# Weight-chunk order for the input projection, and the pacing of the high/low weight splits

A Trainium2 kernel in Tile, reviewed for correctness before it was run.

## The reference

~~~python
import jax, jax.numpy as jnp
from jax import lax
import numpy as np
D_MODEL = 1024
BATCH = 1
SEQ = 256
DEPTH = 2
ATTN_WIDTH = D_MODEL // 2
ATTN_HEAD_DIM = 64
ATTN_HEADS = ATTN_WIDTH // ATTN_HEAD_DIM
MOBA_BLOCK = 256
MOBA_TOPK = 3
Q_CHUNK = 128
SSD_INNER = D_MODEL // 2
SSD_HEAD_DIM = 64
SSD_HEADS = SSD_INNER // SSD_HEAD_DIM
SSD_GROUPS = 2
SSD_STATE = 128
SSD_CONV = 4
SSD_CHUNK = 256
SSD_CONV_CH = SSD_INNER + 2 * SSD_GROUPS * SSD_STATE
IN_COLS = 3 * ATTN_WIDTH + SSD_INNER + SSD_CONV_CH + SSD_HEADS
MIX_WIDTH = ATTN_WIDTH + SSD_INNER
CONF_KERNEL = 31
FFN_HIDDEN = -(-8 * D_MODEL // (3 * 256)) * 256
N_EVEN = (DEPTH + 1) // 2
N_ODD = DEPTH // 2
DN_ALPHA = (2 * DEPTH) ** 0.25
DN_BETA = (8 * DEPTH) ** -0.25
LN_EPS = 1e-5
RMS_EPS = 1e-5
kernel_name = 'moba_mamba2_conformer_deepnorm_hybrid'
def layer_norm(x, g, b):
    xf = x.astype(jnp.float32)
    mu = xf.mean(-1, keepdims=True)
    var = jnp.square(xf - mu).mean(-1, keepdims=True)
    y = (xf - mu) * lax.rsqrt(var + LN_EPS) * g.astype(jnp.float32) + b.astype(jnp.float32)
    return y.astype(x.dtype)
def pad_seq(x, mult, axis=1):
    p = (-x.shape[axis]) % mult
    if p == 0:
        return x
    pads = [(0, 0)] * x.ndim
    pads[axis] = (0, p)
    return jnp.pad(x, pads)
def causal_depthwise_conv(x, w, b):
    k_w, ch = w.shape
    y = lax.conv_general_dilated(x, w[:, None, :].astype(x.dtype), window_strides=(1,),
                                 padding=[(k_w - 1, 0)],
                                 dimension_numbers=('NWC', 'WIO', 'NWC'),
                                 feature_group_count=ch)
    return y + b
def alibi_slopes(n):
    return 2.0 ** (-8.0 * jnp.arange(1, n + 1, dtype=jnp.float32) / n)
def moba_attention(q, k, v):
    bsz, seq, heads, dh = q.shape
    n_blk = -(-seq // MOBA_BLOCK)
    n_sel = min(MOBA_TOPK, max(n_blk - 1, 1))
    n_qc = seq // Q_CHUNK
    k_blk = pad_seq(k, MOBA_BLOCK).transpose(0, 2, 1, 3).reshape(bsz, heads, n_blk, MOBA_BLOCK, dh)
    v_blk = pad_seq(v, MOBA_BLOCK).transpose(0, 2, 1, 3).reshape(bsz, heads, n_blk, MOBA_BLOCK, dh)
    k_mean = k_blk.mean(axis=3)
    q_ch = q.transpose(0, 2, 1, 3).reshape(bsz, heads, n_qc, Q_CHUNK, dh)
    slopes = alibi_slopes(heads)
    scale = dh ** -0.5
    h_idx = jnp.arange(heads)[:, None, None]
    blk_ids = jnp.arange(n_blk)
    in_blk = jnp.arange(MOBA_BLOCK)
    def one_chunk(n):
        b = n // n_qc
        c = n % n_qc
        qi = q_ch[b, :, c]
        kb, vb, km = k_blk[b], v_blk[b], k_mean[b]
        q_start = c * Q_CHUNK
        own = q_start // MOBA_BLOCK
        q_pos = q_start + jnp.arange(Q_CHUNK)
        gate = jnp.einsum('hqd,hnd->hqn', qi, km).astype(jnp.float32)
        gate = jnp.where(blk_ids < own, gate, -jnp.inf)
        _, sel = lax.top_k(gate, n_sel)
        valid = sel < own
        k_sel = kb[h_idx, sel]
        v_sel = vb[h_idx, sel]
        s_sel = jnp.einsum('hqd,hqkjd->hqkj', qi, k_sel).astype(jnp.float32) * scale
        dist_sel = (q_pos[None, :, None, None] - (sel[..., None] * MOBA_BLOCK + in_blk)).astype(jnp.float32)
        s_sel = jnp.where(valid[..., None], s_sel - slopes[:, None, None, None] * dist_sel, -jnp.inf)
        k_own = kb[:, own]
        v_own = vb[:, own]
        s_own = jnp.einsum('hqd,hjd->hqj', qi, k_own).astype(jnp.float32) * scale
        dist_own = q_pos[:, None] - (own * MOBA_BLOCK + in_blk)[None, :]
        s_own = jnp.where(dist_own >= 0,
                          s_own - slopes[:, None, None] * dist_own.astype(jnp.float32), -jnp.inf)
        scores = jnp.concatenate([s_sel.reshape(heads, Q_CHUNK, n_sel * MOBA_BLOCK), s_own], axis=-1)
        p = jax.nn.softmax(scores, axis=-1).astype(v.dtype)
        p_sel = p[..., :n_sel * MOBA_BLOCK].reshape(heads, Q_CHUNK, n_sel, MOBA_BLOCK)
        p_own = p[..., n_sel * MOBA_BLOCK:]
        return (jnp.einsum('hqkj,hqkjd->hqd', p_sel, v_sel)
                + jnp.einsum('hqj,hjd->hqd', p_own, v_own))
    out = lax.map(one_chunk, jnp.arange(bsz * n_qc))
    return out.reshape(bsz, n_qc, heads, Q_CHUNK, dh).transpose(0, 1, 3, 2, 4).reshape(bsz, seq, heads * dh)
def ssd_chunked_scan(xs, dt, a, bm, cm):
    bsz, seq, heads, hp = xs.shape
    groups, n_st = bm.shape[2], bm.shape[3]
    rep = heads // groups
    L = SSD_CHUNK
    xs_p, dt_p, bm_p, cm_p = [pad_seq(t, L) for t in (xs, dt, bm, cm)]
    n_c = xs_p.shape[1] // L
    x_dt = (xs_p * dt_p[..., None].astype(xs.dtype)).reshape(bsz, n_c, L, groups, rep, hp)
    bm_c = bm_p.reshape(bsz, n_c, L, groups, n_st)
    cm_c = cm_p.reshape(bsz, n_c, L, groups, n_st)
    a_dt = (dt_p * a).reshape(bsz, n_c, L, groups, rep).transpose(0, 3, 4, 1, 2)
    a_cs = jnp.cumsum(a_dt, axis=-1)
    causal = jnp.tril(jnp.ones((L, L), dtype=bool))
    seg = jnp.where(causal, a_cs[..., :, None] - a_cs[..., None, :], -jnp.inf)
    decay_in = jnp.exp(seg).astype(xs.dtype)
    cb = jnp.einsum('bclgn,bcsgn->bgcls', cm_c, bm_c)
    y_diag = jnp.einsum('bgrcls,bcsgrp->bclgrp', cb[:, :, None] * decay_in, x_dt)
    decay_to_end = jnp.exp(a_cs[..., -1:] - a_cs).astype(xs.dtype).transpose(0, 3, 4, 1, 2)
    chunk_states = jnp.einsum('bcsgn,bcsgrp->bcgrpn', bm_c, x_dt * decay_to_end[..., None])
    chunk_decay = jnp.exp(a_cs[..., -1])
    def step(h, inp):
        st, dec = inp
        return h * dec[..., None, None] + st, h
    h0 = jnp.zeros((bsz, groups, rep, hp, n_st), jnp.float32)
    _, h_in = lax.scan(step, h0, (jnp.moveaxis(chunk_states.astype(jnp.float32), 1, 0),
                                  jnp.moveaxis(chunk_decay, -1, 0)))
    decay_from_start = jnp.exp(a_cs).astype(xs.dtype).transpose(0, 3, 4, 1, 2)
    y_off = jnp.einsum('bclgn,cbgrpn->bclgrp', cm_c, h_in.astype(xs.dtype)) * decay_from_start[..., None]
    return (y_diag + y_off).reshape(bsz, n_c * L, heads, hp)[:, :seq]
def gated_rmsnorm(y, z, w):
    g = (y * jax.nn.silu(z)).astype(jnp.float32)
    sh = g.shape
    g = g.reshape(sh[0], sh[1], SSD_GROUPS, -1)
    g = g * lax.rsqrt(jnp.mean(jnp.square(g), axis=-1, keepdims=True) + RMS_EPS)
    return (g.reshape(sh) * w.astype(jnp.float32)).astype(y.dtype)
def moba_ssd_mixer(x, w_in, conv_w, conv_b, dt_bias, a_log, d_skip, norm_w, w_out):
    bsz, seq, _ = x.shape
    h = x @ w_in
    cuts = [ATTN_WIDTH, 2 * ATTN_WIDTH, 3 * ATTN_WIDTH, 3 * ATTN_WIDTH + SSD_INNER,
            3 * ATTN_WIDTH + SSD_INNER + SSD_CONV_CH]
    q, k, v, z, xbc, dt = jnp.split(h, cuts, axis=-1)
    hs = (bsz, seq, ATTN_HEADS, ATTN_HEAD_DIM)
    attn = moba_attention(q.reshape(hs), k.reshape(hs), v.reshape(hs))
    xbc = jax.nn.silu(causal_depthwise_conv(xbc, conv_w, conv_b))
    xs, bm, cm = jnp.split(xbc, [SSD_INNER, SSD_INNER + SSD_GROUPS * SSD_STATE], axis=-1)
    xs = xs.reshape(bsz, seq, SSD_HEADS, SSD_HEAD_DIM)
    bm = bm.reshape(bsz, seq, SSD_GROUPS, SSD_STATE)
    cm = cm.reshape(bsz, seq, SSD_GROUPS, SSD_STATE)
    dt = jax.nn.softplus((dt + dt_bias).astype(jnp.float32))
    a = -jnp.exp(a_log.astype(jnp.float32))
    y = ssd_chunked_scan(xs, dt, a, bm, cm) + xs * d_skip[:, None]
    y = gated_rmsnorm(y.reshape(bsz, seq, SSD_INNER), z, norm_w)
    return jnp.concatenate([attn, y], axis=-1) @ w_out
def conformer_conv_module(x, w_pw1, b_pw1, dw_w, dw_b, ln_g, ln_b, w_pw2, b_pw2):
    h = x @ w_pw1 + b_pw1
    val, gate = jnp.split(h, 2, axis=-1)
    h = val * jax.nn.sigmoid(gate)
    h = causal_depthwise_conv(h, dw_w, dw_b)
    h = jax.nn.silu(layer_norm(h, ln_g, ln_b))
    return h @ w_pw2 + b_pw2
def swiglu_ffn(x, w_gate, w_up, w_down):
    return (jax.nn.silu(x @ w_gate) * (x @ w_up)) @ w_down
def setup_inputs(seed: int = 0) -> dict:
    key = jax.random.key(seed)
    ks = jax.random.split(key, 32)
    f32 = jnp.float32
    def nrm(k, shape, scale):
        return jax.random.normal(k, shape, f32) * scale
    dt_init = jnp.exp(jax.random.uniform(ks[5], (N_EVEN, SSD_HEADS), f32)
                      * (np.log(0.1) - np.log(0.001)) + np.log(0.001))
    inp = {
        'x': nrm(ks[0], (BATCH, SEQ, D_MODEL), 1.0),
        'mix_w_in': nrm(ks[1], (N_EVEN, D_MODEL, IN_COLS), D_MODEL ** -0.5),
        'ssd_conv_w': nrm(ks[2], (N_EVEN, SSD_CONV, SSD_CONV_CH), SSD_CONV ** -0.5),
        'ssd_conv_b': nrm(ks[3], (N_EVEN, SSD_CONV_CH), 0.02),
        'ssd_dt_bias': dt_init + jnp.log(-jnp.expm1(-dt_init)),
        'ssd_a_log': jnp.log(jax.random.uniform(ks[6], (N_EVEN, SSD_HEADS), f32, 1.0, 16.0)),
        'ssd_d': 1.0 + nrm(ks[7], (N_EVEN, SSD_HEADS), 0.02),
        'ssd_norm_w': 1.0 + nrm(ks[8], (N_EVEN, SSD_INNER), 0.02),
        'mix_w_out': nrm(ks[9], (N_EVEN, MIX_WIDTH, D_MODEL), MIX_WIDTH ** -0.5 * DN_BETA),
        'conv_w_pw1': nrm(ks[10], (N_ODD, D_MODEL, 2 * D_MODEL), D_MODEL ** -0.5),
        'conv_b_pw1': nrm(ks[11], (N_ODD, 2 * D_MODEL), 0.02),
        'conv_dw_w': nrm(ks[12], (N_ODD, CONF_KERNEL, D_MODEL), CONF_KERNEL ** -0.5),
        'conv_dw_b': nrm(ks[13], (N_ODD, D_MODEL), 0.02),
        'conv_ln_g': 1.0 + nrm(ks[14], (N_ODD, D_MODEL), 0.02),
        'conv_ln_b': nrm(ks[15], (N_ODD, D_MODEL), 0.02),
        'conv_w_pw2': nrm(ks[16], (N_ODD, D_MODEL, D_MODEL), D_MODEL ** -0.5 * DN_BETA),
        'conv_b_pw2': nrm(ks[17], (N_ODD, D_MODEL), 0.02),
        'ffn_w_gate': nrm(ks[18], (DEPTH, D_MODEL, FFN_HIDDEN), D_MODEL ** -0.5),
        'ffn_w_up': nrm(ks[19], (DEPTH, D_MODEL, FFN_HIDDEN), D_MODEL ** -0.5),
        'ffn_w_down': nrm(ks[20], (DEPTH, FFN_HIDDEN, D_MODEL), FFN_HIDDEN ** -0.5 * DN_BETA),
        'ln_mix_g': 1.0 + nrm(ks[21], (DEPTH, D_MODEL), 0.02),
        'ln_mix_b': nrm(ks[22], (DEPTH, D_MODEL), 0.02),
        'ln_ffn_g': 1.0 + nrm(ks[23], (DEPTH, D_MODEL), 0.02),
        'ln_ffn_b': nrm(ks[24], (DEPTH, D_MODEL), 0.02),
    }
    return inp
def reference(x, mix_w_in, ssd_conv_w, ssd_conv_b, ssd_dt_bias, ssd_a_log, ssd_d, ssd_norm_w,
              mix_w_out, conv_w_pw1, conv_b_pw1, conv_dw_w, conv_dw_b, conv_ln_g, conv_ln_b,
              conv_w_pw2, conv_b_pw2, ffn_w_gate, ffn_w_up, ffn_w_down,
              ln_mix_g, ln_mix_b, ln_ffn_g, ln_ffn_b):
    for layer in range(DEPTH):
        j = layer // 2
        if layer % 2 == 0:
            mixed = moba_ssd_mixer(x, mix_w_in[j], ssd_conv_w[j], ssd_conv_b[j], ssd_dt_bias[j],
                                   ssd_a_log[j], ssd_d[j], ssd_norm_w[j], mix_w_out[j])
        else:
            mixed = conformer_conv_module(x, conv_w_pw1[j], conv_b_pw1[j], conv_dw_w[j], conv_dw_b[j],
                                          conv_ln_g[j], conv_ln_b[j], conv_w_pw2[j], conv_b_pw2[j])
        x = layer_norm(DN_ALPHA * x + mixed, ln_mix_g[layer], ln_mix_b[layer])
        x = layer_norm(DN_ALPHA * x + swiglu_ffn(x, ffn_w_gate[layer], ffn_w_up[layer], ffn_w_down[layer]),
                       ln_ffn_g[layer], ln_ffn_b[layer])
    return x
_first_inputs = setup_inputs
def setup_inputs(seed=0):
    import zlib
    import numpy as np
    out = dict(_first_inputs(seed))
    spreads = {}
    factors = {'ssd_conv_b': 8.0,
     'ssd_d': 8.0,
     'ssd_norm_w': 8.0,
     'conv_b_pw1': 8.0,
     'conv_dw_b': 6.031,
     'conv_ln_g': 8.0,
     'conv_ln_b': 8.0,
     'conv_b_pw2': 4.056}
    for name, (base, spread) in spreads.items():
        noise = np.random.default_rng([zlib.crc32(name.encode()), seed]).standard_normal(out[name].shape)
        drawn = base * np.exp(spread * noise) if base else spread * noise
        out[name] = __import__('jax').numpy.asarray(drawn.astype(out[name].dtype))
    for name, factor in factors.items():
        out[name] = (out[name] * factor).astype(out[name].dtype)
    return out
_narrow_inputs = setup_inputs
def setup_inputs(seed=0):
    out = dict(_narrow_inputs(seed))
    wider = {'ssd_d': 3.98, 'ssd_norm_w': 3.65, 'conv_ln_g': 3.54, 'conv_ln_b': 3.55}
    for name, times in wider.items():
        mean = out[name].mean()
        out[name] = (mean + times * (out[name] - mean)).astype(out[name].dtype)
    return out
_drawn_inputs = setup_inputs
def setup_inputs(seed=0):
    import zlib
    import numpy as np
    out = dict(_drawn_inputs(seed))
    spreads = {}
    factors = {}
    for name, (base, spread) in spreads.items():
        noise = np.random.default_rng([zlib.crc32(name.encode()), seed]).standard_normal(out[name].shape)
        drawn = base * np.exp(spread * noise) if base else spread * noise
        out[name] = __import__('jax').numpy.asarray(drawn.astype(out[name].dtype))
    for name, factor in factors.items():
        out[name] = (out[name] * factor).astype(out[name].dtype)
    return out
~~~

## The kernel before

This version gave wrong values:

~~~text
output 0 (1, 256, 1024): relative error 6.380e-02 (under 2e-2 is asked for); farthest at (0, 0, 563): -0.8671905398368835 for -0.33368632197380066
~~~

~~~python
from contextlib import ExitStack
import numpy as np
import concourse.bass as bass
import concourse.tile as tile
from concourse import mybir
from concourse.masks import make_identity
from concourse._compat import with_exitstack
F32 = mybir.dt.float32
F32R = mybir.dt.float32r
AF = mybir.ActivationFunctionType
ALU = mybir.AluOpType
AX = mybir.AxisListType
PSUM = bass.MemoryType.PSUM
P = 128
S = 256
D = 1024
KT = D // P
HID = 2816
NJ = HID // P
CONF = 31
PAD = CONF - 1
ALPHA = 4.0 ** 0.25
EPS = 1e-5
NEG = -1e30
C_CW, C_CB, C_BPW, C_DW, C_DB, C_LG, C_LB, C_WDT = 0, 32, 40, 56, 304, 312, 320, 328
NPRM = 392
R_SSD, NSSD, R_LN, R_BP2 = 0, 536, 536, 536 + 8 * 1024
N_IN, N_OUT, N_FFN, N_PW1, N_PW2 = 12, 4, 33, 8, 4
NCHUNK = N_IN + N_OUT + 2 * N_FFN + N_PW1 + N_PW2
RING = 5
NX = 3
PE_T = [6, 6, 6, 7, 7, 8, 8, 10]
POOL_T = [11, 11, 11, 11, 11, 10, 10, 8]
class Flow:
    def __init__(self, nc, pool, w):
        self.nc, self.pool, self.w = nc, pool, w
        self.raw, self.parts = [], []
        self.steps = 0
        self.pieces = [4, 2, 2] + [2] * (NCHUNK - 3)
        self.todo = [(i, c) for i, n in enumerate(self.pieces) for c in range(n)]
        self.pos = 0
        self.done = 0
        self.tasks = []
        self.n = 0
        self.hold = False
        self.ready = set()
    def load(self, c=None):
        i = len(self.raw) if c is None or c == 0 else len(self.raw) - 1
        if i >= NCHUNK:
            return
        if i == len(self.raw):
            self.raw.append(self.pool.tile([P, 2048], F32, name=f"wr{i}", tag="wr", bufs=3))
        if c is None:
            self.nc.sync.dma_start(self.raw[i], self.w[i])
        else:
            n = 2048 // self.pieces[i]
            self.nc.sync.dma_start(self.raw[i][:, c * n:(c + 1) * n],
                                   self.w[i][:, c * n:(c + 1) * n])
    def split(self):
        nc = self.nc
        i, c = self.todo[self.steps]
        self.steps += 1
        if c == 0:
            while len(self.raw) < min(i + 3, NCHUNK):
                self.load()
            self.parts.append(
                (self.pool.tile([P, 2048], F32R, name=f"wh{i}", tag="wh", bufs=RING),
                 self.pool.tile([P, 2048], F32R, name=f"wl{i}", tag="wl", bufs=RING)))
        n = 2048 // self.pieces[i]
        sl = slice(c * n, (c + 1) * n)
        hi, lo = self.parts[i]
        nc.scalar.activation(hi[:, sl], self.raw[i][:, sl], AF.Copy)
        nc.vector.tensor_sub(lo[:, sl], self.raw[i][:, sl], hi[:, sl])
    def may_split(self):
        return self.steps < len(self.todo) and self.todo[self.steps][0] < self.done + RING
    def next(self):
        i = self.pos
        self.pos += 1
        while self.steps < len(self.todo) and self.todo[self.steps][0] <= i:
            self.split()
        return self.parts[i]
    def free(self, n=1):
        self.done += n
    def add(self, gen, delay=0):
        self.tasks.append([gen, delay])
    def step(self):
        for t in list(self.tasks):
            if t[1] > 0:
                t[1] -= 1
                continue
            try:
                next(t[0])
            except StopIteration:
                self.tasks.remove(t)
    def tick(self):
        self.n += 1
        if not self.hold and self.may_split():
            behind = self.todo[self.steps][0] <= self.pos
            if behind or self.n % 2 == 0:
                self.split()
        self.step()
    def drain(self):
        while self.tasks:
            self.step()
    def until(self, *names):
        while not set(names) <= self.ready:
            self.step()
@with_exitstack
def trunk(ctx: ExitStack, tc: tile.TileContext, w, prm, rows, x, xt, out):
    nc = tc.nc
    act, vec, pe, pool = nc.scalar, nc.vector, nc.tensor, nc.gpsimd
    cp = ctx.enter_context(tc.tile_pool(name="cp", bufs=1))
    wp = ctx.enter_context(tc.tile_pool(name="wp", bufs=1))
    pacc = ctx.enter_context(tc.tile_pool(name="pacc", bufs=4, space=PSUM))
    pgu = ctx.enter_context(tc.tile_pool(name="pgu", bufs=2, space=PSUM))
    pms = ctx.enter_context(tc.tile_pool(name="pms", bufs=2, space=PSUM))
    ctx.enter_context(tc.manual_schedule())
    flow = Flow(nc, wp, w)
    tick = flow.tick
    def acc_bank(name):
        return pacc.tile([P, 512], F32, name=name, tag="acc")
    def acc4(n):
        return [[acc_bank(f"{n}{t}{f}") for f in range(2)] for t in range(2)]
    def misc(name):
        return pms.tile([P, 512], F32, name=name, tag="misc")
    def gu(name):
        return pgu.tile([P, 512], F32, name=name, tag="gu")
    def mm3(o, lh, ll, rh, rl, start, stop):
        pe.matmul(o, lh, rh, start=start, stop=False)
        pe.matmul(o, lh, rl, start=False, stop=False)
        pe.matmul(o, ll, rh, start=False, stop=stop)
    def half(t):
        return slice(t * P, (t + 1) * P)
    def cols(f):
        return slice(f * 512, (f + 1) * 512)
    xh = cp.tile([P, KT, S], F32R, name="xh")
    xl = cp.tile([P, KT, S], F32R, name="xl")
    xtok = cp.tile([P, 2, D], F32, name="xtok")
    prmt = cp.tile([P, NPRM], F32, name="prmt")
    ident = cp.tile([P, P], F32, name="ident")
    make_identity(nc, ident)
    mhalf = cp.tile([P, 4], F32, name="mhalf")
    pool.memset(mhalf, -0.5)
    def rsqrt(dst, src, scale, n):
        t = cp.tile([P, n], F32, name="rs", tag=f"rs{n}", bufs=4)
        if scale == 1.0:
            pool.tensor_scalar(t, src, EPS, None, op0=ALU.add)
        else:
            pool.tensor_scalar(t, src, scale, EPS, op0=ALU.mult, op1=ALU.add)
        pool.tensor_tensor(dst, t, mhalf[:, :n], ALU.pow)
    def ln_rows(i):
        t = cp.tile([P, 2, D], F32, name=f"gb{i}", tag="lngb")
        nc.sync.dma_start(t, rows[R_LN + i * 2 * D:R_LN + (i + 1) * 2 * D]
                          .rearrange("(a d) -> a d", a=2).partition_broadcast(P))
        return t
    class Norm:
        def __init__(self, n, acc, gb, alpha):
            self.n, self.acc, self.gb, self.alpha = n, acc, gb, alpha
            self.st = [cp.tile([P, 2, 6], F32, name=f"st{n}{t}", tag=f"st{t}") for t in range(2)]
            self.mv = [cp.tile([P, 2], F32, name=f"mv{n}{t}", tag=f"mv{t}") for t in range(2)]
            self.rstd = [cp.tile([P, 1], F32, name=f"rd{n}{t}", tag=f"rd{t}") for t in range(2)]
        def sum(self, t, f):
            r = xtok[:, t, cols(f)]
            if self.alpha == 1.0:
                vec.tensor_add(r, self.acc[t][f], r)
            else:
                vec.scalar_tensor_tensor(r, r, self.alpha, self.acc[t][f],
                                         op0=ALU.mult, op1=ALU.add)
            vec.bn_stats(self.st[t][:, f, :], r)
        def stat(self, t):
            vec.bn_aggr(self.mv[t], self.st[t])
            rsqrt(self.rstd[t], self.mv[t][:, 1:2], 1.0, 1)
            for f in range(2):
                r = xtok[:, t, cols(f)]
                vec.scalar_tensor_tensor(r, r, self.mv[t][:, 0:1], self.gb[:, 0, cols(f)],
                                         op0=ALU.subtract, op1=ALU.mult)
        def fin(self, t, f):
            r = xtok[:, t, cols(f)]
            vec.scalar_tensor_tensor(r, r, self.rstd[t], self.gb[:, 1, cols(f)],
                                     op0=ALU.mult, op1=ALU.add)
        def flip(self, t, f):
            ps = misc(f"lt{self.n}{t}{f}")
            for i in range(4):
                pe.transpose(ps[:, half(i)], xtok[:, t, half(4 * f + i)], ident)
            src = ps.rearrange("p (i t) -> p i t", i=4)
            hi, lo = [v[:, 4 * f:4 * f + 4, half(t)] for v in (xh, xl)]
            act.activation(hi, src, AF.Copy)
            return lambda: vec.tensor_sub(lo, src, hi)
    def boundary(n, tail, acc, gb, head, alpha=ALPHA):
        nm = Norm(n, acc, gb, alpha)
        while flow.may_split():
            flow.split()
        flow.hold = True
        tail(0, 0, (0, 1))
        nm.sum(0, 0)
        tail(0, 1, (0, 1))
        nm.sum(0, 1)
        nm.stat(0)
        tail(1, 0, (0, 1))
        nm.fin(0, 0)
        nm.fin(0, 1)
        if head is None:
            for f in range(2):
                nc.sync.dma_start(out[0, half(0), cols(f)], xtok[:, 0, cols(f)])
            nm.sum(1, 0)
            tail(1, 1, (0, 1))
            nm.sum(1, 1)
            nm.stat(1)
            for f in range(2):
                nm.fin(1, f)
                nc.sync.dma_start(out[0, half(1), cols(f)], xtok[:, 1, cols(f)])
            return
        tail(1, 1, (0,))
        lo0 = nm.flip(0, 0)
        nm.sum(1, 0)
        tail(1, 1, (1,))
        flow.free(2)
        lo1 = nm.flip(0, 1)
        lo0()
        lo1()
        nm.sum(1, 1)
        nm.stat(1)
        nm.fin(1, 0)
        nm.fin(1, 1)
        def middle():
            flow.hold = False
            l0 = nm.flip(1, 0)
            l1 = nm.flip(1, 1)
            l0()
            l1()
        head(middle)
    def wstat(name):
        hi, lo = flow.next()
        o = gu(name).rearrange("p (c t) -> p c t", c=2)
        for c in range(2):
            for k in range(KT):
                sl = slice(k * 256 + c * P, k * 256 + (c + 1) * P)
                mm3(o[:, c, :], hi[:, sl], lo[:, sl], xh[:, k, :], xl[:, k, :],
                    k == 0, k == KT - 1)
                if k % 4 == 3:
                    if c == 1 and k == KT - 1:
                        flow.free()
                    tick()
        return o
    def by_halves(name, evac):
        def head(middle):
            ch = [flow.next() for _ in range(NX)]
            for t in range(2):
                banks = [gu(f"{name}{t}{b}") for b in range(2)]
                for i, (hi, lo) in enumerate(ch):
                    o = banks[i % 2][:, (i // 2) * 256:(i // 2) * 256 + 256]
                    for k in range(KT):
                        sl = slice(k * 256, (k + 1) * 256)
                        mm3(o, xh[:, k, half(t)], xl[:, k, half(t)], hi[:, sl], lo[:, sl],
                            k == 0, k == KT - 1)
                        if k == 3:
                            tick()
                    if t == 1:
                        flow.free()
                    flow.add(evac(i, t, o))
                    tick()
                if t == 0:
                    middle()
        return head
    def xstat_out(acc, lh, ll, ks):
        for n, kk in enumerate(ks[:-2]):
            hi, lo = flow.next()
            for j, k in enumerate(kk):
                for t in range(2):
                    for f in range(2):
                        sl = slice(j * 1024 + f * 512, j * 1024 + f * 512 + 512)
                        mm3(acc[t][f], lh[k][:, half(t)], ll[k][:, half(t)], hi[:, sl], lo[:, sl],
                            n == 0 and j == 0, False)
                    if j == 1 and t == 1:
                        flow.free()
                    tick()
        ch = [flow.next() for _ in range(2)]
        def tail(t, f, parts):
            for n in parts:
                hi, lo = ch[n]
                for j, k in enumerate(ks[n - 2]):
                    sl = slice(j * 1024 + f * 512, j * 1024 + f * 512 + 512)
                    mm3(acc[t][f], lh[k][:, half(t)], ll[k][:, half(t)], hi[:, sl], lo[:, sl],
                        False, n == 1 and j == 1)
                tick()
        return tail
    class Ffn:
        def __init__(self, n):
            self.n, self.h = n, {}
        def head(self, scope, middle):
            self.st, self.fp = scope
            by_halves(f"fh{self.n}", self.evac)(middle)
        def tiles(self, j):
            self.h[j] = tuple(self.fp.tile([P, S], F32R, name=f"{a}{self.n}_{j}", tag=a, bufs=7)
                              for a in ("hh", "hl"))
            return self.h[j]
        def evac(self, i, t, o):
            if t == 0:
                self.tiles(i)
            hh, hl = self.h[i]
            sg = self.fp.tile([P, P], F32, name="sgt", tag="sgt", bufs=3)
            act.activation(sg, o[:, :P], AF.Silu)
            vec.tensor_mul(sg, sg, o[:, P:])
            yield
            ps = misc(f"ht{i}{t}")
            pe.transpose(ps[:, :P], sg, ident)
            act.activation(hh[:, half(t)], ps[:, :P], AF.Copy)
            vec.tensor_sub(hl[:, half(t)], ps[:, :P], hh[:, half(t)])
        def side(self, j, o):
            hh, hl = self.tiles(j)
            sg = self.fp.tile([P, S], F32, name="sg", tag="sg", bufs=3)
            h = self.fp.tile([P, S], F32, name="h", tag="h", bufs=3)
            act.activation(sg, o[:, 0, :], AF.Silu)
            yield
            vec.tensor_mul(h, sg, o[:, 1, :])
            act.activation(hh, h, AF.Copy)
            vec.tensor_sub(hl, h, hh)
        def run(self):
            nd = NJ // 2
            acc = None
            for j in range(NX, NJ):
                o = wstat(f"f{self.n}_{j}")
                flow.add(self.side(j, o))
                if j % 2 == 1 and j < NJ - 1:
                    d = (j - 3) // 2
                    if acc is None:
                        acc = acc4(f"fa{self.n}")
                    hi, lo = flow.next()
                    for i in range(2):
                        hh, hl = self.h[2 * d + i]
                        for t in range(2):
                            for f in range(2):
                                sl = slice(i * 1024 + f * 512, i * 1024 + f * 512 + 512)
                                mm3(acc[t][f], hh[:, half(t)], hl[:, half(t)],
                                    hi[:, sl], lo[:, sl], d == 0 and i == 0, False)
                            if i == 1 and t == 1:
                                flow.free()
                            tick()
            flow.drain()
            ch = [flow.next() for _ in range(2)]
            def tail(t, f, parts):
                for n in parts:
                    hi, lo = ch[n]
                    for i in range(2):
                        hh, hl = self.h[2 * (nd - 2 + n) + i]
                        sl = slice(i * 1024 + f * 512, i * 1024 + f * 512 + 512)
                        mm3(acc[t][f], hh[:, half(t)], hl[:, half(t)], hi[:, sl], lo[:, sl],
                            False, n == 1 and i == 1)
                    tick()
            return acc, tail
    l0 = ExitStack()
    lp = l0.enter_context(tc.tile_pool(name="l0", bufs=1))
    def tk(name, dt=F32):
        return lp.tile([P, S], dt, name=name, tag="tk", bufs=16)
    xtr = wp.tile([P, KT, S], F32, name="xtr", tag="wr", bufs=3)
    wdt = lp.tile([P, 64], F32, name="wdt")
    rowt = lp.tile([P, NSSD], F32, name="rowt")
    nc.sync.dma_start(wdt, prm[:, C_WDT:C_WDT + 64])
    xt3 = xt.rearrange("(k p) t -> p k t", p=P)
    pdt = misc("pdt")
    def dt_mm(t, k):
        pe.matmul(pdt[:, t * 8:t * 8 + 8], xtr[:, k, half(t)], wdt[:, 8 * k:8 * k + 8],
                  start=k == 0, stop=k == KT - 1)
    for c in range(4):
        ks = slice(2 * c, 2 * c + 2)
        nc.sync.dma_start(xtr[:, ks, :], xt3[:, ks, :])
        if c:
            flow.load(c - 1)
        act.activation(xh[:, ks, :], xtr[:, ks, :], AF.Copy)
        vec.tensor_sub(xl[:, ks, :], xtr[:, ks, :], xh[:, ks, :])
        for k in range(2 * c, 2 * c + 2):
            dt_mm(0, k)
    flow.load(3)
    flow.load(0)
    nc.sync.dma_start(prmt, prm)
    flow.load(1)
    nc.sync.dma_start(rowt, rows[R_SSD:R_SSD + NSSD].partition_broadcast(P))
    dtb, alog, dsk, nw = rowt[:, 0:8], rowt[:, 8:16], rowt[:, 16:24], rowt[:, 24:536]
    tri = lp.tile([P, 384], F32, name="tri")
    pool.memset(tri, 1.0)
    for c in (0, 256):
        pool.affine_select(tri[:, c:c + P], tri[:, c:c + P], pattern=[[1, P]],
                           compare_op=ALU.is_ge, fill=0.0, base=0, channel_multiplier=-1)
    dist = lp.tile([P, 384], F32, name="dist")
    for c, b in ((0, 0), (128, -128), (256, 0)):
        pool.iota(dist[:, c:c + P], pattern=[[1, P]], base=b, channel_multiplier=-1,
                  allow_small_or_imprecise_dtypes=True)
        if c != 128:
            pool.affine_select(dist[:, c:c + P], dist[:, c:c + P], pattern=[[-1, P]],
                               compare_op=ALU.is_ge, fill=NEG, base=0, channel_multiplier=1)
    sel32 = lp.tile([8, 8], F32, name="sel32")
    pool.memset(sel32, 0.0)
    pool.affine_select(sel32, sel32, pattern=[[1, 8]], compare_op=ALU.not_equal,
                       fill=1.0, base=0, channel_multiplier=-1)
    sel = lp.tile([8, 8], F32R, name="sel")
    pool.tensor_copy(sel, sel32)
    qs = lp.tile([P, 4], F32, name="qs")
    for h in range(8):
        pool.memset(qs[(h % 2) * 64:(h % 2) * 64 + 64, h // 2:h // 2 + 1], 0.125 * 2.0 ** (h + 1))
    xbc, ready = {}, flow.ready
    def conv4(o, tiles):
        a = [lp.tile([P, S], F32, name=f"ca{c}", tag="ca", bufs=4) for c in tiles]
        cw = [prmt[:, C_CW + 4 * c:C_CW + 4 * c + 4] for c in tiles]
        for i, c in enumerate(tiles):
            act.activation(a[i], o[:, i, :], AF.Identity, scale=cw[i][:, 3:4],
                           bias=prmt[:, C_CB + c:C_CB + c + 1])
        yield
        for s in (1, 2, 3):
            for i in range(2):
                vec.scalar_tensor_tensor(a[i][:, s:], o[:, i, :S - s], cw[i][:, 3 - s:4 - s],
                                         a[i][:, s:], op0=ALU.mult, op1=ALU.add)
            if s == 2:
                yield
        yield
        for i, c in enumerate(tiles):
            xbc[c] = tk(f"xbc{c}")
            act.activation(xbc[c], a[i], AF.Silu)
            ready.add(c)
    u, dt, e, rr, r2, ser, nadt = [lp.tile([P, 2, 8], F32, name=n) for n in
                                   ("u", "dt", "e", "rr", "r2", "ser", "nadt")]
    aexp = lp.tile([P, 8], F32, name="aexp")
    acs = lp.tile([P, 16], F32, name="acs")
    cth = lp.tile([8, S], F32R, name="cth")
    ctl = lp.tile([8, S], F32R, name="ctl")
    cbm = lp.tile([P, 2, 384], F32, name="cbm")
    xdt = lp.tile([P, 2, 8, 64], F32, name="xdt")
    xsd = lp.tile([P, 2, 8, 64], F32, name="xsd")
    ys = [xsd[:, t].rearrange("p h d -> p (h d)") for t in range(2)]
    tri0, ones = tri[:, 0:P], tri[:, P:2 * P]
    def ssd():
        for k in range(KT):
            dt_mm(1, k)
        yield
        vec.tensor_add(u, pdt[:, :16].rearrange("p (t h) -> p t h", t=2),
                       dtb[:, None, :].to_broadcast([P, 2, 8]))
        vec.tensor_scalar(e, u, -1.0, None, op0=ALU.mult)
        vec.tensor_tensor(e, e, u, ALU.min)
        while not {4, 5, 6, 7} <= ready:
            yield
        for g in range(2):
            pcb = misc(f"pcb{g}")
            pe.matmul(pcb[:, 0:256], xbc[4 + g][:, 0:P], xbc[6 + g], start=True, stop=True)
            pe.matmul(pcb[:, 256:384], xbc[4 + g][:, P:], xbc[6 + g][:, P:], start=True, stop=True)
            vec.tensor_mul(cbm[:, g, :], pcb[:, :384], tri)
            yield
        while not {0, 1, 2, 3} <= ready:
            yield
        act.activation(e, e, AF.Exp)
        act.activation(aexp, alog, AF.Exp)
        yield
        vec.tensor_scalar(rr, e, 2.0, None, op0=ALU.add)
        vec.reciprocal(rr, rr)
        vec.tensor_mul(rr, rr, e)
        vec.tensor_mul(r2, rr, rr)
        yield
        vec.tensor_scalar(ser, r2, 2.0 / 17, None, op0=ALU.mult)
        for m in (15, 13, 11, 9):
            vec.scalar_tensor_tensor(ser, ser, 2.0 / m, r2, op0=ALU.add, op1=ALU.mult)
        yield
        for m in (7, 5, 3):
            vec.scalar_tensor_tensor(ser, ser, 2.0 / m, r2, op0=ALU.add, op1=ALU.mult)
        vec.scalar_tensor_tensor(ser, ser, 2.0, rr, op0=ALU.add, op1=ALU.mult)
        vec.scalar_tensor_tensor(dt, u, 0.0, ser, op0=ALU.max, op1=ALU.add)
        vec.tensor_mul(nadt, dt, aexp[:, None, :].to_broadcast([P, 2, 8]))
        yield
        pcs = misc("pcs")
        pe.matmul(pcs[:, 0:8], tri0, nadt[:, 0, :], start=True, stop=True)
        pe.matmul(pcs[:, 8:16], ones, nadt[:, 0, :], start=True, stop=False)
        pe.matmul(pcs[:, 8:16], tri0, nadt[:, 1, :], start=False, stop=True)
        vec.tensor_scalar(acs, pcs[:, :16], -1.0, None, op0=ALU.mult)
        pct = misc("pct")
        pe.matmul(pct[:8, 0:P], nadt[:, 0, :], tri0, start=True, stop=True)
        pe.matmul(pct[:8, P:S], nadt[:, 0, :], ones, start=True, stop=False)
        pe.matmul(pct[:8, P:S], nadt[:, 1, :], tri0, start=False, stop=True)
        act.activation(cth, pct[:8, :S], AF.Copy)
        vec.tensor_sub(ctl, pct[:8, :S], cth)
        yield
        for t in range(2):
            px = misc(f"px{t}")
            for c in range(4):
                pe.transpose(px[:, half(c)], xbc[c][:, half(t)], ident)
            px3 = px.rearrange("p (h d) -> p h d", h=8)
            vec.tensor_mul(xdt[:, t], px3, dt[:, t, :][:, :, None].to_broadcast([P, 8, 64]))
            vec.tensor_mul(xsd[:, t], px3, dsk[:, :, None].to_broadcast([P, 8, 64]))
            yield
        py = [acc_bank(f"py{t}") for t in range(2)]
        ems = {}
        def decay(h):
            pb = misc(f"pb{h}")
            sl = sel[:, h:h + 1].to_broadcast([8, P])
            pe.matmul(pb[:, :S], sl, cth, start=True, stop=False)
            pe.matmul(pb[:, :S], sl, ctl, start=False, stop=True)
            em = lp.tile([P, 384], F32, name=f"em{h}", tag="em", bufs=3)
            act.activation(em[:, 0:256], pb[:, 0:256], AF.Relu, bias=acs[:, h:h + 1])
            act.activation(em[:, 256:384], pb[:, P:256], AF.Relu, bias=acs[:, 8 + h:9 + h])
            act.activation(em, em, AF.Exp, scale=-1.0)
            vec.tensor_mul(em, em, cbm[:, h // 4, :])
            ems[h] = em
        def apply(h):
            em = ems.pop(h)
            hs = slice(h * 64, h * 64 + 64)
            pe.matmul(py[0][:, hs], em[:, 0:P], xdt[:, 0, h, :], start=True, stop=True)
            pe.matmul(py[1][:, hs], em[:, P:256], xdt[:, 0, h, :], start=True, stop=False)
            pe.matmul(py[1][:, hs], em[:, 256:384], xdt[:, 1, h, :], start=False, stop=True)
        for h in range(8):
            decay(h)
            if h:
                apply(h - 1)
            yield
        yield
        apply(7)
        yield
        for t in range(2):
            vec.tensor_add(ys[t], py[t], ys[t])
        ready.add("y")
    qk = {}
    def qk_evac(o, n, scaled):
        for c in range(2):
            qk[n + c] = tk(f"qk{n + c}")
            act.activation(qk[n + c], o[:, c, :], AF.Copy,
                           scale=qs[:, n + c:n + c + 1] if scaled else 1.0)
        ready.add(f"qk{n}")
        yield
    def xstat_in(n):
        ch = [flow.next() for _ in range(2)]
        o = []
        for t in range(2):
            o.append(gu(f"{n}{t}"))
            for k in range(KT):
                hi, lo = ch[k // 4]
                sl = slice((k % 4) * 512, (k % 4) * 512 + 512)
                mm3(o[t], xh[:, k, half(t)], xl[:, k, half(t)], hi[:, sl], lo[:, sl],
                    k == 0, k == KT - 1)
                if t == 1 and k % 4 == 3:
                    flow.free()
                if k % 2 == 1:
                    tick()
            yield o[t]
    v = lp.tile([P, 2, 512], F32, name="v")
    sm = lp.tile([P, 8, 2], F32, name="sm")
    mx = lp.tile([P, 8, 2], F32, name="mx")
    mh, ml = {}, {}
    pts = {}
    def softmax(hs):
        scs = {}
        def scores(h):
            b, c = (h % 2) * 64, h // 2
            ps = misc(f"ps{h}")
            pe.matmul(ps[:, 0:P], qk[c][b:b + 64, 0:P], qk[4 + c][b:b + 64, 0:P],
                      start=True, stop=True)
            pe.matmul(ps[:, P:384], qk[c][b:b + 64, P:], qk[4 + c][b:b + 64, :],
                      start=True, stop=True)
            sc = lp.tile([P, 384], F32, name=f"sc{h}", tag="sc", bufs=3)
            for t, sl in ((0, slice(0, P)), (1, slice(P, 384))):
                vec.tensor_tensor_reduce(sc[:, sl], ps[:, sl], dist[:, sl], -(2.0 ** -(h + 1)),
                                         3e38, ALU.add, ALU.min, mx[:, h, t:t + 1])
                act.activation(sc[:, sl], sc[:, sl], AF.Exp, scale=-1.0, bias=mx[:, h, t:t + 1],
                               accum_out=sm[:, h, t:t + 1])
            scs[h] = sc
        def flip(h):
            pt = misc(f"pt{h}")
            for i in range(3):
                pe.transpose(pt[:, half(i)], scs[h][:, half(i)], ident)
            pts[h] = lp.tile([P, 384], F32, name=f"pts{h}", tag="pts", bufs=4)
            act.activation(pts[h], pt[:, :384], AF.Copy)
        for h in hs:
            scores(h)
            yield
            if h > hs[0]:
                flip(h - 1)
                yield
        yield
        flip(hs[-1])
        ready.add(f"p{hs[-1]}")
    def attend(hs):
        po = gu(f"po{hs[0]}").rearrange("p (t d) -> p t d", t=2)
        for h in hs:
            o = slice((h % 4) * 64, (h % 4) * 64 + 64)
            vs = slice(h * 64, h * 64 + 64)
            pe.matmul(po[:, 0, o], pts[h][:, 0:P], v[:, 0, vs], start=True, stop=True)
            pe.matmul(po[:, 1, o], pts[h][:, P:256], v[:, 0, vs], start=True, stop=False)
            pe.matmul(po[:, 1, o], pts[h][:, 256:384], v[:, 1, vs], start=False, stop=True)
        rs = lp.tile([P, 4, 2], F32, name=f"rs{hs[0]}", tag="rsm", bufs=2)
        vec.reciprocal(rs, sm[:, hs[0]:hs[0] + 4, :])
        at = lp.tile([P, 2, 256], F32, name=f"at{hs[0]}", tag="at", bufs=1)
        for t in range(2):
            vec.tensor_mul(at[:, t].rearrange("p (h d) -> p h d", h=4),
                           po[:, t].rearrange("p (h d) -> p h d", h=4),
                           rs[:, :, t][:, :, None].to_broadcast([P, 4, 64]))
        yield
        for c in range(2):
            to_k(hs[0] // 2 + c, [at[:, t, half(c)] for t in range(2)])
            yield
    def to_k(k, srcs):
        pt = misc(f"mt{k}")
        for t in range(2):
            pe.transpose(pt[:, half(t)], srcs[t], ident)
        mh[k], ml[k] = tk(f"mh{k}", F32R), tk(f"ml{k}", F32R)
        act.activation(mh[k], pt[:, :S], AF.Copy)
        vec.tensor_sub(ml[k], pt[:, :S], mh[k])
    ss = lp.tile([P, 2, 2], F32, name="ss")
    rg = lp.tile([P, 2, 2], F32, name="rg")
    def gated(t, pz):
        y = ys[t]
        zs = lp.tile([P, 512], F32, name=f"zs{t}", tag="zs", bufs=1)
        act.activation(zs, pz, AF.Silu)
        vec.tensor_mul(y, y, zs)
        ready.add(f"z{t}")
        yield
        for g in range(2):
            sq = lp.tile([P, S], F32, name=f"sq{t}{g}", tag="ca", bufs=4)
            act.activation(sq, y[:, g * 256:(g + 1) * 256], AF.Square,
                           accum_out=ss[:, t, g:g + 1])
        rsqrt(rg[:, t, :], ss[:, t, :], 1.0 / 256, 2)
        yield
        for g in range(2):
            sl = slice(g * 256, (g + 1) * 256)
            vec.scalar_tensor_tensor(y[:, sl], y[:, sl], rg[:, t, g:g + 1], nw[:, sl],
                                     op0=ALU.mult, op1=ALU.mult)
        if t == 1:
            yield
            while "p7" not in ready:
                yield
            for c in range(4):
                to_k(4 + c, [ys[t][:, half(c)] for t in range(2)])
                if c % 2:
                    yield
    for n, tiles in enumerate(((4, 5), (6, 7), (0, 1), (2, 3))):
        o = wstat(f"xbc{tiles[0]}")
        flow.add(conv4(o, tiles))
        if n == 0:
            flow.add(ssd(), 1)
    for t, o in enumerate(xstat_in("v")):
        act.activation(v[:, t, :], o, AF.Copy)
    for n, (name, c) in enumerate((("q", 0), ("k", 4), ("q", 2), ("k", 6))):
        o = wstat(f"{name}{c}")
        flow.add(qk_evac(o, c, name == "q"))
        if n == 1:
            flow.add(softmax(range(0, 4)), 1)
    nc.sync.dma_start(xtok, x[0].rearrange("(t p) d -> p t d", p=P))
    gb = ln_rows(0)
    flow.until("p3", "qk6", "y")
    flow.add(attend(range(0, 4)))
    flow.step()
    flow.add(softmax(range(4, 8)), 1)
    for t, o in enumerate(xstat_in("z")):
        flow.add(gated(t, o))
    flow.until("p7", "z1")
    flow.add(attend(range(4, 8)))
    flow.step()
    flow.step()
    acc = acc4("op")
    tail = xstat_out(acc, mh, ml, [(0, 1), (2, 3), (4, 5), (6, 7)])
    flow.drain()
    dg, dgn = [None], sum(PE_T)
    def to_ffn0():
        l0.close()
        dgp = ctx.enter_context(tc.tile_pool(name="dg", bufs=1))
        dg[0] = dgp.tile([P, dgn, P], F32, name="dg")
        return scope("f0")
    def scope(name):
        st = ExitStack()
        return st, st.enter_context(tc.tile_pool(name=name, bufs=1))
    dw = prmt[:, C_DW:C_DW + 8 * CONF].rearrange("p (c k) -> p c k", c=8)
    def diagonals():
        n = 0
        for c in range(8):
            for k in range(PE_T[c]):
                act.activation(dg[0][:, n, :], ident, AF.Copy, scale=dw[:, c, k:k + 1])
                n += 1
                yield
                yield
    f0 = Ffn(0)
    boundary(0, tail, acc, gb, lambda m: f0.head(to_ffn0(), m))
    flow.add(diagonals(), 4)
    gb = ln_rows(1)
    acc, tail = f0.run()
    co = []
    def to_conv():
        f0.st.close()
        co.append(ctx.enter_context(tc.tile_pool(name="co", bufs=1)))
        return scope("ci")
    class Conv:
        def head(self, middle):
            self.st, self.p = to_conv()
            self.zt = co[0].tile([P, 2, D], F32, name="zt")
            self.bp2 = co[0].tile([P, D], F32, name="bp2")
            nc.sync.dma_start(self.bp2, rows[R_BP2:R_BP2 + D].partition_broadcast(P))
            self.st4 = co[0].tile([P, 2, 4, 6], F32, name="st4")
            self.pt = {}
            self.live = []
            by_halves("pwh", self.evac)(middle)
        def evac(self, c, t, o):
            xc = self.p.tile([P, 256], F32, name=f"xc{c}{t}", tag="xc", bufs=3)
            act.activation(xc, o, AF.Copy)
            yield
            if t == 0:
                self.pt[c] = acc_bank(f"pt{c}").rearrange("p (c t) -> p c t", c=2)
            for i in range(2):
                pe.transpose(self.pt[c][:, i, half(t)], xc[:, half(i)], ident)
            if t == 1:
                self.glu(c, self.pt.pop(c))
        def glu(self, c, o):
            if c > 3:
                flow.until(f"add{c - 4}")
            sg = self.p.tile([P, S], F32, name=f"sg{c}", tag="sg", bufs=2)
            act.activation(sg, o[:, 1, :], AF.Sigmoid, bias=prmt[:, C_BPW + 8 + c:C_BPW + 9 + c])
            hp = self.p.tile([P, PAD + S], F32, name=f"hp{c}", tag="hp", bufs=4)
            vec.memset(hp[:, :PAD], 0.0)
            vec.scalar_tensor_tensor(hp[:, PAD:], o[:, 0, :], prmt[:, C_BPW + c:C_BPW + c + 1], sg,
                                     op0=ALU.add, op1=ALU.mult)
            self.live.append(c)
            flow.add(self.taps_pe(c, hp), 1)
            flow.add(self.taps_pool(c, hp), 1)
        def taps_pe(self, c, hp):
            while c > 3 and f"add{c - 4}" not in flow.ready:
                yield
            pc = acc_bank(f"pc{c}")[:, :S]
            n0, n = sum(PE_T[:c]), PE_T[c]
            for k in range(n):
                pe.matmul(pc, dg[0][:, n0 + k, :], hp[:, k:k + S], start=k == 0, stop=k == n - 1)
                if k % 2 == 1:
                    yield
            flow.add(self.taps_dve(c, hp, pc))
        def taps_dve(self, c, hp, pc):
            for k in range(PE_T[c], CONF - POOL_T[c]):
                vec.scalar_tensor_tensor(pc, hp[:, k:k + S], dw[:, c, k:k + 1], pc,
                                         op0=ALU.mult, op1=ALU.add)
                if (k - PE_T[c]) % 2 == 1:
                    yield
            while f"pool{c}" not in flow.ready:
                yield
            yield
            a = self.p.tile([P, S], F32, name=f"hc{c}", tag="hc", bufs=2)
            vec.tensor_add(a, pc, self.ap[c])
            flow.ready.add(f"add{c}")
            yield
            ps = misc(f"ct{c}")
            for t in range(2):
                pe.transpose(ps[:, half(t)], a[:, half(t)], ident)
            act.activation(self.zt[:, :, half(c)], ps[:, :S].rearrange("p (t c) -> p t c", t=2),
                           AF.Copy)
            flow.ready.add(f"zt{c}")
            if c % 2 == 1:
                while f"zt{c - 1}" not in flow.ready:
                    yield
                for t in range(2):
                    vec.bn_stats(self.st4[:, t, c // 2, :],
                                 self.zt[:, t, (c - 1) * P:(c + 1) * P])
                flow.ready.add(f"st{c}")
        ap = {}
        def taps_pool(self, c, hp):
            while c > 2 and f"add{c - 3}" not in flow.ready:
                yield
            ap = self.ap[c] = self.p.tile([P, S], F32, name=f"ap{c}", tag="ap", bufs=3)
            for k in range(CONF - POOL_T[c], CONF):
                if k == CONF - POOL_T[c]:
                    act.activation(ap, hp[:, k:k + S], AF.Identity, scale=dw[:, c, k:k + 1],
                                   bias=prmt[:, C_DB + c:C_DB + c + 1])
                else:
                    pr = self.p.tile([P, S], F32, name=f"pr{c}{k}", tag="pr", bufs=4)
                    act.activation(pr, hp[:, k:k + S], AF.Copy, scale=dw[:, c, k:k + 1])
                    pool.tensor_tensor(ap, ap, pr, ALU.add)
                yield
            flow.ready.add(f"pool{c}")
        def run(self):
            for c in range(NX, 8):
                self.glu(c, wstat(f"pw{c}"))
            flow.until("st1", "st3", "st5", "st7")
            self.st.close()
            self.st, p = scope("cl")
            zt = self.zt
            mv = p.tile([P, 2, 2], F32, name="cmv")
            rstd = p.tile([P, 2], F32, name="crs")
            for t in range(2):
                vec.bn_aggr(mv[:, t, :], self.st4[:, t])
            rsqrt(rstd, mv[:, :, 1], 1.0, 2)
            mh, ml = {}, {}
            for f in range(2):
                for t in range(2):
                    z = zt[:, t, cols(f)]
                    vec.tensor_scalar(z, z, mv[:, t, 0:1], rstd[:, t:t + 1],
                                      op0=ALU.subtract, op1=ALU.mult)
            for c in range(8):
                ps = misc(f"cb{c}")
                for t in range(2):
                    pe.transpose(ps[:, half(t)], zt[:, t, half(c)], ident)
                sw = p.tile([P, S], F32, name=f"sw{c}", tag="sw", bufs=3)
                mh[c] = p.tile([P, S], F32R, name=f"ch{c}")
                ml[c] = p.tile([P, S], F32R, name=f"cl{c}")
                act.activation(sw, ps[:, :S], AF.Silu, scale=prmt[:, C_LG + c:C_LG + c + 1],
                               bias=prmt[:, C_LB + c:C_LB + c + 1])
                vec.tensor_copy(mh[c], sw)
                vec.tensor_sub(ml[c], sw, mh[c])
            def residual():
                yield
                for t in range(2):
                    vec.scalar_tensor_tensor(xtok[:, t, :], xtok[:, t, :], ALPHA, self.bp2,
                                             op0=ALU.mult, op1=ALU.add)
                    yield
            flow.add(residual())
            acc = acc4("p2")
            tail = xstat_out(acc, mh, ml, [(0, 1), (2, 3), (4, 5), (6, 7)])
            flow.drain()
            return acc, tail
    cv = Conv()
    boundary(1, tail, acc, gb, cv.head)
    gb = ln_rows(2)
    acc, tail = cv.run()
    def to_ffn1():
        cv.st.close()
        return scope("f1")
    f1 = Ffn(1)
    boundary(2, tail, acc, gb, lambda m: f1.head(to_ffn1(), m), alpha=1.0)
    gb = ln_rows(3)
    acc, tail = f1.run()
    boundary(3, tail, acc, gb, None)
    f1.st.close()
def _chunks(i):
    w_in, w_out = i['mix_w_in'][0], i['mix_w_out'][0]
    def ws(*blocks):
        c = np.concatenate([b.reshape(KT, P, 1, P) for b in blocks], axis=2)
        return c.transpose(1, 0, 2, 3).reshape(P, 2048)
    def cols(m, c):
        return m[:, c * P:(c + 1) * P]
    def rows2(m, c):
        return m[c * 256:(c + 1) * 256].reshape(2, P, D).transpose(1, 0, 2).reshape(P, 2048)
    def half(m, c):
        return m[c * 512:(c + 1) * 512].reshape(4, P, 512).transpose(1, 0, 2).reshape(P, 2048)
    out = []
    for c in (20, 22, 16, 18, 0, 2, 4, 6):
        out.append(ws(cols(w_in, c), cols(w_in, c + 1)))
    for c in (1024, 1536):
        out += [half(w_in[:, c:c + 512], 0), half(w_in[:, c:c + 512], 1)]
    out += [rows2(w_out, c) for c in range(4)]
    def ffn(n):
        g, u, d = i['ffn_w_gate'][n], i['ffn_w_up'][n], i['ffn_w_down'][n]
        for j in range(NJ):
            out.append(ws(cols(g, j), cols(u, j)))
            if j % 2 == 1 and j >= 3:
                out.append(rows2(d, (j - 3) // 2))
        out.append(rows2(d, NJ // 2 - 1))
    ffn(0)
    for c in range(8):
        out.append(ws(cols(i['conv_w_pw1'][0], c), cols(i['conv_w_pw1'][0], 8 + c)))
    out += [rows2(i['conv_w_pw2'][0], c) for c in range(4)]
    ffn(1)
    return np.stack(out)
def _params(i):
    def tiles(a, n):
        return a.reshape(n, P, -1).transpose(1, 0, 2).reshape(P, -1)
    prm = np.concatenate([
        tiles(i['ssd_conv_w'][0].T, 8), tiles(i['ssd_conv_b'][0], 8), tiles(i['conv_b_pw1'][0], 16),
        tiles(i['conv_dw_w'][0].T, 8), tiles(i['conv_dw_b'][0], 8),
        tiles(i['conv_ln_g'][0], 8), tiles(i['conv_ln_b'][0], 8),
        tiles(i['mix_w_in'][0][:, 3072:3080], 8)], axis=1)
    rows = np.concatenate(
        [i['ssd_dt_bias'][0], i['ssd_a_log'][0], i['ssd_d'][0], i['ssd_norm_w'][0]]
        + [i[n][l] for l in range(2) for n in
           ('ln_mix_g', 'ln_mix_b', 'ln_ffn_g', 'ln_ffn_b')]
        + [i['conv_b_pw2'][0]])
    return prm, rows
def kernel(**inputs):
    import concourse.bacc as _bacc
    import concourse.tile as _tile
    from concourse.bass_utils import run_bass_kernel_spmd as _run
    i = {k: np.asarray(v) for k, v in inputs.items()}
    prm, rows = _params(i)
    host = {'in_w_dram': _chunks(i), 'in_prm_dram': prm, 'in_rows_dram': rows,
            'in_x_dram': i['x'], 'in_xt_dram': i['x'][0].T}
    nc = _bacc.Bacc("TRN2", target_bir_lowering=False, num_devices=1)
    arrays, args = {}, []
    for name, a in host.items():
        a = np.ascontiguousarray(a)
        arrays[name] = a
        args.append(nc.dram_tensor(name, a.shape, mybir.dt.from_np(a.dtype),
                                   kind="ExternalInput").ap())
    args.append(nc.dram_tensor("out_0_dram", (1, S, D), F32, kind="ExternalOutput").ap())
    with _tile.TileContext(nc) as tc:
        trunk(tc, *args)
    r = _run(nc, [arrays], core_ids=[0])
    return r.results[0]["out_0_dram"]
~~~

## The change

The kernel streams weights as 2048-column chunks through a ring, and splits each chunk into a high and a low F32R part for three-pass matmuls. The host now packs the input-projection chunks in the order the device takes them: the convolved columns, then v, then q and k interleaved by head group, then z. `Flow.tick` now issues a split piece at every tick while the ring has room. The scalar and vector engines therefore work as far ahead of the matmuls as the five slots permit.

~~~diff
--- before.py
+++ after.py
@@ -94,11 +94,9 @@
                 self.tasks.remove(t)
     def tick(self):
         self.n += 1
         if not self.hold and self.may_split():
-            behind = self.todo[self.steps][0] <= self.pos
-            if behind or self.n % 2 == 0:
-                self.split()
+            self.split()
         self.step()
     def drain(self):
         while self.tasks:
             self.step()
@@ -827,12 +825,14 @@
         return m[c * 256:(c + 1) * 256].reshape(2, P, D).transpose(1, 0, 2).reshape(P, 2048)
     def half(m, c):
         return m[c * 512:(c + 1) * 512].reshape(4, P, 512).transpose(1, 0, 2).reshape(P, 2048)
     out = []
-    for c in (20, 22, 16, 18, 0, 2, 4, 6):
-        out.append(ws(cols(w_in, c), cols(w_in, c + 1)))
-    for c in (1024, 1536):
-        out += [half(w_in[:, c:c + 512], 0), half(w_in[:, c:c + 512], 1)]
+    def block(c):
+        return [half(w_in[:, c:c + 512], h) for h in range(2)]
+    out += [ws(cols(w_in, c), cols(w_in, c + 1)) for c in (20, 22, 16, 18)]
+    out += block(1024)
+    out += [ws(cols(w_in, c), cols(w_in, c + 1)) for c in (0, 4, 2, 6)]
+    out += block(1536)
     out += [rows2(w_out, c) for c in range(4)]
     def ffn(n):
         g, u, d = i['ffn_w_gate'][n], i['ffn_w_up'][n], i['ffn_w_down'][n]
         for j in range(NJ):
~~~

## The check

The check is the build for the chip, then a run in the instruction-level simulator with its race detector on. The run must end, and the outputs must be finite and agree with the reference within bounds. The ways it can end:

A. it passes
B. a data race: two accesses to the same memory (SBUF, PSUM or DRAM) that nothing orders, a PSUM bank conflict among them
C. a semaphore race: a wait that different increments can meet, or an increment or clear that is not ordered with a wait and can change what the wait sees
D. deadlock or hang: instructions wait on each other for ever, whether the build finds the cycle, the simulator stops, or the run times out
E. NaN or inf turns up in an output or on the way
F. wrong values: finite, but they differ from the reference by more than the check allows
G. a read of memory that was never written or still holds another tile's data, or an access out of bounds
H. the build refuses the kernel: no space, an operand or instruction that the hardware rules do not allow, or a check of the builder such as low-precision accumulation
I. the chip stops the program with an error

## The review, before the run

**Chunk order, host against device.** The device calls `wstat` for xbc tiles (4,5), (6,7), (0,1), (2,3). It then runs `xstat_in("v")` (two chunks), `wstat` for q0, k4, q2, k6, and `xstat_in("z")` (two chunks).
- In `w_in`, q is column blocks 0–3, k is 4–7, v starts at 1024, z at 1536, and xbc is blocks 16–23.
- The new host list is 20, 22, 16, 18, `block(1024)`, 0, 4, 2, 6, `block(1536)`. That matches trip by trip and gives 12 chunks, equal to `N_IN`.
- `half` packs rows as `reshape(4, P, 512)`. The device reads chunk `k // 4` at `(k % 4) * 512`, which agrees. `block` is defined after `half`.

**Does this explain the old error?** Under the old order the v pass read q chunks, q0 read k columns, and q2 and k6 read halves of v. Only attention was wrong, since z still fell on indices 10 and 11. `ssd_norm_w` is near 8, so the SSD half dominates `mixed`. Attention of rms about 0.35 adds about 0.12 to a sum of about 3.2, so uncorrelated garbage gives about 5–6 %. The reported 6.4e-2 fits, leaving no sign of a second fault.

**Attention itself.** With S = 256 there is one MoBA block, so the result is causal ALiBi attention.
- `qs` holds 0.125·2^(h+1) and the reduce scales by −2^−(h+1). This leaves the negated score, with `dist` equal to key minus query.
- The min feeds `bias=mx` with `scale=-1.0`, giving exp(score − max). Masked entries become exp of a huge negative number, which is 0.
- The three 128-column blocks of `pts` pair correctly with `v[:, 0]` and `v[:, 1]`.

**Split pacing, wh/wl ring.** `may_split` still demands `self.todo[self.steps][0] < self.done + RING`. Every `flow.free()` in `wstat`, `xstat_in`, `xstat_out`, `by_halves`, `Ffn.run` and `boundary` follows the last matmul of its chunk. A split into a reused slot therefore waits only on matmuls already emitted.

**Raw ring.** Loading chunk i+2 happens at `split(i, 0)`, after all pieces of i−1 were issued. The exception is `xtr`, which shares tag `wr` and is read by `dt_mm(1, k)` at tick 6.
- New sequence: ticks 1–2 split chunk 1, ticks 3–4 chunk 2, ticks 5–6 chunk 3.
- Suppose `wr2` takes the slot of `xtr`. Chunk 2 and 3 splits then wait for `dt_mm(1, k)`.
- Beside the start-up `dt_mm(0, k)`, the PE work before those matmuls is only matmuls on chunks 0 and 1, split earlier, in two fresh `gu` banks. There is no cycle. If a slot from `wr0` is used instead, nothing waits.

**Cycles through PSUM.** An early split could close a cycle only if a matmul waited for a bank reader emitted after that split.
- `gu`: `conv4` finishes reading by its third step, within the four ticks of the next `wstat`. `qk_evac` reads in its first step.
- `misc`: tiles are read in the step that writes them, apart from `pdt` and the two deferred `lo` subtractions, which fit two slots.
- `pacc`: in `Conv`, the `taps_pe` banks for c > 3 are guarded by the `add` names.

The change does not touch `step()`, so task order is unchanged.

**Boundaries.** The forced fill before `hold` leaves exactly three chunks beyond the two tail chunks, equal to `NX`. Splits resume after `middle` into slots freed by `flow.free(2)`.

**SP queue.** `xtok`, `gb` and `bp2` loads wait on nothing emitted later, so later weight loads cannot jam behind them.

**Space, dtypes, bank groups.** Tiles, pools and matmul flags are unchanged from a version that built and ran.

The least trusted place is the start-up interval where `xtr` holds a `wr` slot while splits now run two chunks further ahead.

A 89 %, B 1 %, C 1 %, D 3 %, E 0.5 %, F 4 %, G 0.5 %, H 0.5 %, I 0.5 %

Forecast: A

## The result

The version passed the check.

## Why

**Chunk order decides the values.** `Flow.next` hands out chunks by position only, so the host list must equal the order of calls on the device.

| Index | Device call | Old host chunk | New host chunk |
|---|---|---|---|
| 0–3 | xbc 4, 6, 0, 2 | 20, 22, 16, 18 | same |
| 4, 5 | v, two halves | q 0, q 2 | `block(1024)` |
| 6 | q0 | k 4 | 0 |
| 7 | k4 | k 6 | 4 |
| 8 | q2 | v, first half | 2 |
| 9 | k6 | v, second half | 6 |
| 10, 11 | z, two halves | z | `block(1536)` |

Both lists have twelve chunks, so no later chunk moved. The old order spoiled only attention and still gave finite output with relative error 6.380e-02. The new order passes. Writing `0, 2, 4, 6` in the new line would have given k4 the columns of q2, with no complaint from shapes or counts.

**The split ring is still bounded.** A split now comes at every tick, but only under `self.todo[self.steps][0] < self.done + RING`. `flow.free()` follows the last matmul of its chunk, for instance `if c == 1 and k == KT - 1:` in `wstat`. For its slot, a split into a used `wh` or `wl` tile therefore waits only on readers earlier in the code.

Without that guard a split could stand on the scalar queue ahead of an evacuation. It would wait for a later matmul, whose `gu` bank in turn needed that evacuation. That would be a cycle (not run).

**The raw ring also looks backward, with one exception.** `split` loads chunk i+2 when it starts chunk i, by which time all pieces of chunk i−1 are already emitted.

The exception is the time while `xtr` holds one of the three `wr` slots, beginning with `wr2`, the fourth tile of a three-slot tag. If it takes the slot of `xtr`, its load waits for `dt_mm(1, k)`, which comes later in the code. `ssd` is added after the first `wstat` (ticks 1–4) with delay 1, so those matmuls are emitted at tick 6.
- Ahead of them on the tensor engine stand the start-up `dt_mm(0, k)` matmuls, which read `xtr` and `wdt`, and otherwise only matmuls on chunks 0 and 1, in two unused `gu` banks.
- Chunk 0 is split in `next`, and chunk 1 at ticks 1 and 2. Both precede the split of chunk 2 that would wait for `wr2`.
- `prmt` and `rowt` are loaded ahead of `wr2` on the sync queue.

The wait therefore ends.

**The old pacing had the same shape there.** It split chunk 1 at ticks 1 and 2, chunk 2 at ticks 4 and 5, and the first piece of chunk 3 at tick 6. The new pacing is one piece further by tick 6. The earlier version ran to finite output.

**Task order is untouched.** `tick` still calls `self.step()` exactly once. Only the place of the splits, with the raw loads they issue, moves among the other instructions, so the reads that empty `gu`, `misc` and `pacc` banks keep their order against the matmuls.

**Boundaries.** Two tail chunks plus `NX = 3` fill the five slots exactly. `flow.free(2)` comes after the tail, and splits resume in `middle`.

**Not settled.** The two parts of the change were made together, and neither was run alone. Which slot `wr2` really took is not shown. The margin under 2e-2 is not printed, and no timing shows whether the faster pacing helped.

## On a chip

The pass leaves accuracy on silicon open: the Trainium skill's page "ScalarE: Activation LUTs" describes table-driven cubics with measured `exp` errors up to 165 ULP, and nothing shown says how closely the simulator follows them or the F32R matmuls. The speed that the denser split pacing aims at is likewise not shown.

## The review in hindsight

The forecast was right. Two steps decided it.
- Laying the device's call order beside the packed list showed that the old list fed v, q and k with each other's columns. The estimate of 5–6 % then came near the printed 6.380e-02 and left no need for a second fault.
- Checking that `free()` follows the last matmul, and that `may_split` is unchanged, closed the split ring's part of the risk in the pacing.

There are three flaws. The review says that at start-up "splits now run two chunks further ahead". It did not count the old rule. With `behind` true for chunk 1, and again for chunk 2 once the second `next` had run, the old code had already split all of chunk 2 and one piece of chunk 3 by tick 6. The new code is one piece ahead, so the place named as least trusted had hardly changed.

The list of wrong reads also omits that `k4` received the columns of k 6. That does not alter the conclusion.

The raw-ring item says that if `wr2` takes a slot from `wr0`, "nothing waits". The load of `wr2` is issued in `split` before the first piece of chunk 0 is split, so it would wait for the splits of chunk 0. Those wait on nothing later, so this does not alter the conclusion either.

## What to carry to other kernels

When weights are packed into one stream and taken by position, write the host list beside the device's calls, index by index. Equal shapes and equal counts hide a permutation, and here it showed only as finite, wrong values. When a change alters how far work runs ahead, count the trips under the old rule as well as the new. Then check that each slot is marked free only after its last reader, and trace separately any tile that borrows the same slots.
